# A change to a kernel

A Trainium2 kernel in Tile for eight cores. Each change is traced through the code before it is run; then its result is given, and at the end why.

## The inputs

From the reference program:

~~~python
D_MODEL = 1024
BATCH = 1
SEQ = 1024
DEPTH = 1
FOX_HEADS = 8
FOX_HEAD_DIM = 64
FOX_WIDTH = FOX_HEADS * FOX_HEAD_DIM
Q_BLOCK = 128
GLA_HEADS = 4
GLA_KEY_DIM = 64
GLA_VAL_DIM = 128
GLA_K_WIDTH = GLA_HEADS * GLA_KEY_DIM
GLA_V_WIDTH = GLA_HEADS * GLA_VAL_DIM
GLA_GATE_RANK = 16
GLA_TAU = 16.0
GLA_CHUNK = 64
POOL_WINDOWS = (2, 4, 8, 16)
POOL_GROUPS = len(POOL_WINDOWS)
POOL_GROUP_DIM = 128
POOL_WIDTH = POOL_GROUPS * POOL_GROUP_DIM
N_BRANCHES = 3
RMS_EPS = 1e-6
IN_SPLITS = (FOX_WIDTH, FOX_WIDTH, FOX_WIDTH, FOX_HEADS,
             GLA_K_WIDTH, GLA_K_WIDTH, GLA_V_WIDTH, GLA_GATE_RANK,
             POOL_WIDTH,
             FOX_WIDTH, GLA_V_WIDTH, POOL_WIDTH,
             N_BRANCHES * D_MODEL)
IN_WIDTH = sum(IN_SPLITS)
kernel_name = 'hybrid_fox_gla_pool_gated_block'
_drawn_inputs = setup_float32
def setup_float32(seed: int = 0) -> dict:
    key = jax.random.key(0)
    ks = jax.random.split(key, 18)
    f32 = jnp.float32
    def nrm(k, shape, std):
        return jax.random.normal(k, shape, f32) * std
    return {
        'x': nrm(ks[0], (BATCH, SEQ, D_MODEL), 1.0),
        'c': nrm(ks[1], (BATCH, D_MODEL), 1.0),
        'w_ada': nrm(ks[2], (DEPTH, D_MODEL, 3 * D_MODEL), 0.5 * D_MODEL ** -0.5),
        'b_ada': nrm(ks[3], (DEPTH, 3 * D_MODEL), 0.01),
        'g_pre': 1.0 + nrm(ks[4], (DEPTH, D_MODEL), 0.1),
        'g_post': 1.0 + nrm(ks[5], (DEPTH, D_MODEL), 0.1),
        'w_in': nrm(ks[6], (DEPTH, D_MODEL, IN_WIDTH), D_MODEL ** -0.5),
        'b_forget': 2.0 + nrm(ks[7], (DEPTH, FOX_HEADS), 0.5),
        'w_gla_gate': nrm(ks[8], (DEPTH, GLA_GATE_RANK, GLA_K_WIDTH), GLA_GATE_RANK ** -0.5),
        'b_gla_gate': nrm(ks[9], (DEPTH, GLA_K_WIDTH), 0.1),
        'g_gla_norm': 1.0 + nrm(ks[10], (DEPTH, GLA_V_WIDTH), 0.1),
        'w_pool': nrm(ks[11], (DEPTH, POOL_GROUPS, POOL_GROUP_DIM, POOL_GROUP_DIM), POOL_GROUP_DIM ** -0.5),
        'pool_scale': 1.0 + nrm(ks[12], (DEPTH, POOL_WIDTH), 0.1),
        'w_br_fox': nrm(ks[13], (DEPTH, FOX_WIDTH, D_MODEL), FOX_WIDTH ** -0.5),
        'w_br_gla': nrm(ks[14], (DEPTH, GLA_V_WIDTH, D_MODEL), GLA_V_WIDTH ** -0.5),
        'w_br_pool': nrm(ks[15], (DEPTH, POOL_WIDTH, D_MODEL), POOL_WIDTH ** -0.5),
        'w_out': nrm(ks[16], (DEPTH, D_MODEL, D_MODEL), D_MODEL ** -0.5),
    }
def setup_float32(seed=0):
    import zlib
    import numpy as np
    out = dict(_drawn_inputs(seed))
    spreads = {}
    factors = {'b_ada': 4.411, 'b_gla_gate': 5.77, 'g_gla_norm': 2.82, 'pool_scale': 3.156}
    for name, (base, spread) in spreads.items():
        noise = np.random.default_rng([zlib.crc32(name.encode()), seed]).standard_normal(out[name].shape)
        drawn = base * np.exp(spread * noise) if base else spread * noise
        out[name] = jnp.asarray(drawn.astype(out[name].dtype))
    for name, factor in factors.items():
        out[name] = (out[name] * factor).astype(out[name].dtype)
    return out
def setup_inputs():
    return {k: jnp.asarray(v).astype(jnp.bfloat16) for k, v in setup_float32(0).items()}
~~~

## The kernel

This version passes the check below.

~~~python
import numpy as np
import ml_dtypes
from contextlib import ExitStack
import concourse.bass as bass
from concourse import mybir
from concourse.libnrt import get_dma_mask_from_physical
from concourse.replica_groups import PhysicalAddress, logical_to_physical_core_id
BF = mybir.dt.bfloat16
F32 = mybir.dt.float32
ACTF = mybir.ActivationFunctionType
ALU = mybir.AluOpType
AX = mybir.AxisListType
GROUPS = [list(range(8))]
HEAD = ("core_a", "core_b")
ALLAX = ("core_a", "core_b", "hbm")
O_FQ, O_FK, O_FV, O_FF = 0, 512, 1024, 1536
O_GQ, O_GK, O_GV, O_LR = 1544, 1800, 2056, 2568
O_PU = 2584
O_ZF, O_ZG, O_ZP = 3096, 3608, 4120
O_M = 4632
def input_shard_spec():
    return {
        "x": (None, ALLAX, None),
        "w_ada": (None, None, ALLAX),
        "b_ada": (None, ALLAX),
        "b_forget": (None, ALLAX),
        "w_gla_gate": (None, None, HEAD),
        "b_gla_gate": (None, HEAD),
        "g_gla_norm": (None, HEAD),
        "w_pool": (None, HEAD, None, "hbm"),
        "pool_scale": (None, ALLAX),
    }
def _consts():
    idx = np.arange(128)
    ident = np.eye(128, dtype=np.float32)
    mask_s = np.where(idx[None, :] > idx[:, None], -1e30, 0.0)
    mask_t = mask_s.T
    tri = (idx[:, None] <= idx[None, :]).astype(np.float32)
    ones = np.ones((128, 128), np.float32)
    sel = np.zeros((128, 3, 128), np.float32)
    for k, r in enumerate((5, 6, 7)):
        sel[r, k, :] = 1.0
    cb = np.concatenate([ident, mask_s, mask_t, tri, ones, sel.reshape(128, 384)], axis=1)
    cf = np.concatenate([tri, ones, ident[:, :8]], axis=1)
    bands = np.zeros((4, 128, 2, 144), np.float32)
    for g, w in enumerate((2, 4, 8, 16)):
        tp = idx[:, None]
        t = np.arange(144)[None, :]
        win = ((t - w < tp) & (tp <= t)).astype(np.float32)
        eye = (tp == t).astype(np.float32)
        bands[g, :, 0] = win / np.minimum(t + 1, w) - eye
        bands[g, :, 1] = win / w - eye
    b16 = ml_dtypes.bfloat16
    return cb.astype(b16), cf.astype(np.float32), bands.reshape(4 * 128, 288).astype(b16)
def kernel(tc, ins, outs):
    nc = tc.nc
    out = outs[0]
    x, w_in = ins["x"], ins["w_in"]
    cb_np, cf_np, band_np = _consts()
    cb_d = nc.inline_tensor(cb_np, name="cb_const")
    cf_d = nc.inline_tensor(cf_np, name="cf_const")
    band_d = nc.inline_tensor(band_np, name="band_const")
    half_d = nc.inline_tensor(np.repeat(np.arange(2, dtype=np.float32), 64).reshape(128, 1), name="half_const")
    ET = mybir.EngineType
    V, A, G = nc.vector, nc.scalar, nc.gpsimd
    with (
        tc.sbuf_pool(name="const", bufs=1) as cp,
        tc.psum_pool(name="psm", bufs=8) as psm,
        ExitStack() as st,
    ):
        st.enter_context(tc.manual_schedule(engines={ET.Activation, ET.DVE, ET.PE, ET.SP, ET.Pool}))
        def small():
            return psm.tile([128, 512], F32, name="small")
        rows = cp.tile([8, 128], BF, name="rows")
        rows2 = cp.tile([11, 128], BF, name="rows2")
        cols = cp.tile([128, 8], BF, name="cols")
        cols2 = cp.tile([128, 11], BF, name="cols2")
        c_col, gpre, bada = cols[:], cols2[:, 0:8], cols2[:, 8:11]
        cb = cp.tile([128, 8 * 128], BF, name="cb")
        ident = cp.tile([128, 128], BF, name="ident")
        cf = cp.tile([128, 264], F32, name="cf")
        band = cp.tile([128, 2, 144], BF, name="band")
        bfor = cp.tile([128, 1], BF, name="bfor")
        bgla = cp.tile([128, 1], BF, name="bgla")
        ggla = cp.tile([128, 1], BF, name="ggla")
        pscale = cp.tile([64, 1], BF, name="pscale")
        wgate = cp.tile([16, 128], BF, name="wgate")
        wpool = cp.tile([128, 64], BF, name="wpool")
        halfc = cp.tile([64, 1], F32, name="halfc")
        ident = ident[:]
        mask_s = cb[:, 128:256]
        mask_t = cb[:, 256:384]
        tri = cb[:, 384:512]
        ones = cb[:, 512:640]
        wh = cp.tile([128, 8, 512], BF, name="wh")
        wn = cp.tile([128, 8, 273], BF, name="wn")
        hT = cp.tile([128, 8, 1024], BF, name="hT")
        hT_own = cp.tile([128, 8, 128], BF, name="hT_own")
        hT_half = cp.tile([128, 8, 512], BF, name="hT_half")
        nat = cp.tile([128, 8, 192], BF, name="nat")
        gvn = cp.tile([128, 4, 128], BF, name="gvn")
        lrn = cp.tile([128, 4, 16], BF, name="lrn")
        lrT = cp.tile([16, 512], BF, name="lrT")
        wbr = cp.tile([128, 3, 4, 1024], BF, name="wbr")
        oga = [cp.tile([128, 4, 128], BF, name=f"oga{b}") for b in range(3)]
        gall = cp.tile([128, 8, 128], BF, name="gall")
        og_src = cp.tile([128, 8, 128], BF, name="og_src")
        sall = cp.tile([64, 8, 128], F32, name="sall")
        macc = cp.tile([128, 8, 128], BF, name="macc")
        x_own = cp.tile([128, 1024], BF, name="x_own")
        wmp = st.enter_context(tc.sbuf_pool(name="wmp", bufs=3, reuse_waits="tile"))
        wp = st.enter_context(tc.sbuf_pool(name="work", bufs=1, reuse_waits="tile"))
        def f4(name):
            return wp.tile([128, 1024], F32, name=name, tag="f4", bufs=4)
        def tmp(name):
            return wp.tile([128, 1024], BF, name=name, tag="tmp", bufs=3)
        def big16(name):
            return wmp.tile([128, 8, 1024], BF, name=name, tag="big16")
        hr = big16("hr")[:].rearrange("p (a b) c -> p a (b c)", a=4).rearrange("p a (r f) -> p a r f", r=8)
        wpu = wp.tile([128, 8, 128], BF, name="wpu", tag="pn", bufs=4)
        wpuT = wp.tile([128, 8, 128], BF, name="wpuT", tag="pn", bufs=4)
        wada = wp.tile([128, 8, 384], BF, name="wada", tag="ada")
        gpost = wp.tile([128, 1024], BF, name="gpost")
        def wcols(dst, off, n):
            nc.sync.dma_start(
                out=dst,
                in_=w_in[0, :, bass.ds(off, n)].rearrange("(k p) c -> p k c", p=128),
                allow_slow_non_contiguous=True,
            )
        nc.sync.dma_start(out=x_own[:], in_=x[0])
        A.dma_start(out=ident, in_=cb_d[:, 0:128])
        G.dma_start(out=rows[0:8, :], in_=ins["c"][0, :].rearrange("(k p) -> k p", p=128))
        nc.sync.dma_start(out=wada[:], in_=ins["w_ada"][0].rearrange("(k p) c -> p k c", p=128))
        G.dma_start(out=rows2[0:8, :], in_=ins["g_pre"][0, :].rearrange("(k p) -> k p", p=128))
        G.dma_start(out=rows2[8:11, :], in_=ins["b_ada"][0, :].rearrange("(s p) -> s p", p=128))
        A.preload_act_table_set("natural_log_exp_and_others")
        eps = cp.tile([128, 1], F32, name="eps")
        wz = cp.tile([128, 512], BF, name="wz")
        modc = cp.tile([128, 8, 3], F32, name="modc")
        G.memset(eps[:], 1e-6)
        V.memset(wz[:], 0.0)
        cc1 = ExitStack()
        cc = cc1.enter_context(tc.collective(replica_groups=GROUPS, shared_outs=[modc[:]] + [hr[:, q] for q in range(4)], sems=5))
        pid = nc.partition_id()
        head = pid // 2
        half = pid % 2
        wcols(wh[:, :, 0:64], O_ZF + pid * 64, 64)
        wcols(wh[:, :, 64:128], O_ZP + pid * 64, 64)
        nc.sync.dma_start(out=wpool[:], in_=ins["w_pool"][0, 0])
        wcols(wpu[:], O_PU + head * 128, 128)
        e_c = cp.tile([128, 8], F32, name="e_c")
        r_c = cp.tile([128, 8], F32, name="r_c")
        sc = cp.tile([128, 8], BF, name="sc")
        mcol = cp.tile([128, 3], F32, name="mcol")
        acol = cp.tile([128, 8], F32, name="acol")
        ssq = cp.tile([128, 2], F32, name="ssq")
        ssq1 = cp.tile([128, 1], F32, name="ssq1")
        rstd = cp.tile([128, 1], F32, name="rstd")
        lnt = cp.tile([128, 1], F32, name="lnt")
        eps4 = cp.tile([128, 1], F32, name="eps4")
        modf = modc[:].rearrange("p r s -> p (r s)")
        def warm(n):
            for k in range(n):
                nc.tensor.matmul(small()[:], wz[:, 0:128], wz[:], start=True, stop=True)
        qa = wp.tile([128, 1024], BF, name="qa")
        ka = wp.tile([128, 1024], BF, name="ka")
        ff = cp.tile([128, 8], F32, name="ff")
        sgn = cp.tile([128, 1], F32, name="sgn")
        zer = cp.tile([128, 8], F32, name="zer")
        lfx = cp.tile([128, 8], F32, name="lfx")
        gsc = cp.tile([128, 1], F32, name="gsc")
        bglaf = cp.tile([128, 1], F32, name="bglaf")
        nbgla = cp.tile([128, 1], F32, name="nbgla")
        bforf = cp.tile([128, 1], F32, name="bforf")
        pscf = cp.tile([64, 1], F32, name="pscf")
        G.memset(sgn[0:64, :], -1.0 / 16)
        G.memset(sgn[64:128, :], 1.0 / 16)
        G.memset(zer[:], 0.0)
        G.memset(lfx[:], 0.0)
        G.memset(eps4[:], 4e-6)
        warm(7)
        junk = f4("junk")
        xn = wp.tile([128, 1024], BF, name="xn", tag="pn", bufs=4)
        xT = [cp.tile([128, 512], BF, name=f"xT{q}") for q in range(2)]
        A.activation(junk[:, 0:512], x_own[:, 0:512], ACTF.Square, accum_out=ssq[:, 0:1])
        V.scalar_tensor_tensor(junk[:, 512:1024], x_own[:, 512:1024], 1.0, x_own[:, 512:1024], ALU.mult, ALU.mult, accum_out=ssq[:, 1:2])
        V.tensor_tensor(ssq1[:], ssq[:, 0:1], ssq[:, 1:2], ALU.add)
        A.activation(lnt[:], ssq1[:], ACTF.Ln, scale=1.0 / 1024, bias=eps[:])
        A.activation(rstd[:], lnt[:], ACTF.Exp, scale=-0.5)
        p_c = psm.tile([128, 8], BF, name="small")
        nc.tensor.transpose(p_c[:], rows[:], ident[0:8, 0:8])
        V.tensor_copy(cols[:], p_c[:])
        A.activation(e_c[:], c_col, ACTF.Exp, scale=-1.0)
        V.tensor_scalar(xn[:], x_own[:], rstd[:], None, ALU.mult)
        p_t = [psm.tile([128, 4, 128], F32, name="small") for q in range(2)]
        for k in range(8):
            nc.tensor.matmul(p_t[k // 4][:, k % 4, :], xn[:, k * 128:(k + 1) * 128], ident, start=True, stop=True)
        V.tensor_copy(xT[0][:], p_t[0][:].rearrange("p k t -> p (k t)"))
        A.copy(xT[1][:], p_t[1][:].rearrange("p k t -> p (k t)"))
        V.tensor_scalar(e_c[:], e_c[:], 1.0, None, ALU.add)
        V.reciprocal(r_c[:], e_c[:])
        V.tensor_tensor(sc[:], r_c[:], c_col, ALU.mult)
        p_c2 = psm.tile([128, 11], BF, name="small")
        nc.tensor.transpose(p_c2[:], rows2[:], ident[0:11, 0:11])
        V.tensor_copy(cols2[:], p_c2[:])
        warm(1)
        psm_mod = small()
        for s in range(3):
            for k in range(8):
                nc.tensor.matmul(psm_mod[:, s:s + 1], wada[:, k, s * 128:(s + 1) * 128], sc[:, k:k + 1], start=(k == 0), stop=(k == 7))
        warm(3)
        V.tensor_tensor(mcol[:], psm_mod[:, 0:3], bada, ALU.add)
        inc = {}
        for q in (0, None, 1, 2, 3):
            if q is None:
                inc[4] = cc.remote_dma_broadcast_einops(modc[:], mcol[:], remote_sem=cc.sems[4], repeat="R p f -> S p R f")
            else:
                inc[q] = cc.remote_dma_broadcast_einops(hr[:, q], xT[q // 2][:, (q % 2) * 256:(q % 2 + 1) * 256], remote_sem=cc.sems[q], repeat="R p f -> S p R f")
        cc.wait_inc(cc.sems[4], inc[4], acquire=[modc[:]])
        for q in range(4):
            cc.wait_inc(cc.sems[q], inc[q], acquire=[hr[:, q]])
        cc1.close()
        cc2 = ExitStack()
        cc = cc2.enter_context(tc.collective(replica_groups=GROUPS, shared_outs=[sall[:], oga[0][:], oga[1][:], gall[:]], sems=4))
        p_w = [psm.tile([128, 4, 128], F32, name="small") for q in range(2)]
        for k in range(8):
            nc.tensor.matmul(p_w[k // 4][:, k % 4, :], wpu[:, k, :], ident, start=True, stop=True)
        V.tensor_copy(wpuT[:, 0:4, :], p_w[0][:])
        A.copy(wpuT[:, 4:8, :], p_w[1][:])
        warm(2)
        p_wp = small()
        for k in range(8):
            nc.tensor.matmul(p_wp[:, k * 64:(k + 1) * 64], wpuT[:, k, :], wpool[:], start=True, stop=True)
        A.copy(wn[:, :, 0:64], p_wp[:].rearrange("p (k c) -> p k c", k=8))
        wcols(wn[:, :, 64:128], O_FV + pid * 64, 64)
        wcols(wn[:, :, 128:129], O_FF + pid, 1)
        wcols(wh[:, :, 128:192], O_FQ + pid * 64, 64)
        wcols(wh[:, :, 192:256], O_FK + pid * 64, 64)
        nc.sync.dma_start(out=bfor[:], in_=ins["b_forget"][:, :].to_broadcast([128, 1]))
        wcols(wn[:, :, 257:273], O_LR, 16)
        wcols(wn[:, :, 129:257], O_GV + head * 128, 128)
        nc.sync.dma_start(out=wgate[:, 0:64], in_=ins["w_gla_gate"][0])
        nc.sync.dma_start(out=wgate[:, 64:128], in_=ins["w_gla_gate"][0])
        nc.sync.dma_start(out=bgla[0:64, :], in_=ins["b_gla_gate"][0, :].unsqueeze(1))
        nc.sync.dma_start(out=bgla[64:128, :], in_=ins["b_gla_gate"][0, :].unsqueeze(1))
        nc.sync.dma_start(out=cf[:], in_=cf_d[:])
        nc.sync.dma_start(out=cb[:], in_=cb_d[:])
        wcols(wh[:, :, 256:320], O_GQ + head * 64, 64)
        wcols(wh[:, :, 320:384], O_GK + head * 64, 64)
        wcols(wh[:, :, 384:512], O_ZG + head * 128, 128)
        landed = []
        scr = cp.tile([1, 32], BF, name="scr")
        def big_load(dst, src, probe):
            n = len(landed)
            if n >= 3:
                nc.sync.dma_start(out=scr[0:1, n:n + 1], in_=landed[n - 3])
            nc.sync.dma_start(out=dst, in_=src)
            landed.append(probe)
        wms = {}
        def load_wm(b):
            wms[b] = big16("wm")
            c0 = O_M + (2, 0, 1)[b] * 1024
            for k in range(0, 8, 2):
                big_load(wms[b][:, k:k + 2, :], w_in[0, k * 128:(k + 2) * 128, c0:c0 + 1024].rearrange("(k p) c -> p k c", p=128), wms[b][0:1, k, 0:1])
        load_wm(0)
        nc.sync.dma_start(out=band[:], in_=band_d[bass.ds(head * 128, 128), :].rearrange("p (a b) -> p a b", a=2))
        nc.sync.dma_start(out=pscale[:], in_=ins["pool_scale"][0, :].unsqueeze(1))
        nc.sync.dma_start(out=ggla[:], in_=ins["g_gla_norm"][0, :].unsqueeze(1))
        nc.sync.dma_start(out=halfc[:], in_=half_d[bass.ds(half * 64, 64), :])
        load_wm(1)
        load_wm(2)
        big_load(gpost[:], ins["g_post"][:, :].to_broadcast([128, 1024]), gpost[0:1, 0:1])
        for b in range(3):
            w = ins[("w_br_pool", "w_br_fox", "w_br_gla")[b]][0].rearrange("(j p) d -> p j d" if b == 2 else "(p j) d -> p j d", j=4)
            for j in range(0, 4, 2):
                big_load(wbr[:, b, j:j + 2], w[:, j:j + 2], wbr[0:1, b, j, 0:1])
        V.scalar_tensor_tensor(acol[:], modf[:, 8:16], 1.0, gpre, ALU.add, ALU.mult)
        for k in range(8):
            src = hr[:, k // 2, :, (k % 2) * 128:(k % 2 + 1) * 128]
            dst = hT[:, k, :].rearrange("p (r t) -> p r t", r=8)
            if k in (3,):
                A.activation(dst, src, ACTF.Identity, scale=acol[:, k:k + 1], bias=modf[:, k:k + 1])
            else:
                V.tensor_scalar(dst, src, acol[:, k:k + 1], modf[:, k:k + 1], ALU.mult, ALU.add)
        gcol = cp.tile([128, 8], BF, name="gcol")
        G.tensor_copy(gcol[:], modf[:, 16:24])
        for k in range(8):
            G.tensor_copy(hT_half[:, k, :], hT[:, k, bass.ds(half * 512, 512)])
        V.tensor_copy(hT_own[:], hT[:, :, bass.ds(pid * 128, 128)])
        G.tensor_copy(bforf[:], bfor[:])
        G.memset(qa[64:96, :], 0.0)
        G.memset(qa[64:66, :], 1.0)
        G.memset(ka[64:96, :], 0.0)
        G.memset(nat[:, :, 128:192], 1.0)
        G.memset(og_src[:], 0.0)
        G.tensor_copy(bglaf[:], bgla[:])
        G.tensor_scalar(nbgla[:], bgla[:], -1.0, None, ALU.mult)
        G.tensor_copy(pscf[:], pscale[:])
        G.tensor_copy(gsc[:], ggla[:])
        def proj(c0, c1, h, src=None):
            ps = small()
            for k in range(8):
                mv = hT[:, k, h * 512:(h + 1) * 512] if src is None else src[:, k, :]
                nc.tensor.matmul(ps[0:c1 - c0, :], wh[:, k, c0:c1], mv, start=(k == 0), stop=(k == 7))
            return ps
        p_z = [small(), small()]
        for k in range(8):
            for h in range(2):
                nc.tensor.matmul(p_z[h][:], wh[:, k, 0:128], hT[:, k, h * 512:(h + 1) * 512], start=(k == 0), stop=(k == 7))
        szp = wp.tile([64, 1024], BF, name="szp")[:]
        szf = wp.tile([64, 1024], BF, name="szf")[:]
        A.preload_act_table_set("silu_and_others")
        for h in range(2):
            A.activation(szp[:, h * 512:(h + 1) * 512], p_z[h][64:128, :], ACTF.Silu)
            A.activation(szf[:, h * 512:(h + 1) * 512], p_z[h][0:64, :], ACTF.Silu)
        A.preload_act_table_set("natural_log_exp_and_others")
        gg = wp.tile([128, 1024], F32, name="gg")
        for h in range(2):
            hs = slice(h * 512, (h + 1) * 512)
            pg = small()
            for k in range(4):
                nc.tensor.matmul(pg[:, k * 128:(k + 1) * 128], gcol[:, 4 * h + k:4 * h + k + 1].to_broadcast([128, 128]), ident, start=True, stop=True)
            V.tensor_copy(gg[:, hs], pg[:])
        def nat_pair(t):
            ps = small()
            for i in range(2):
                for k in range(8):
                    nc.tensor.matmul(ps[:, i * 129:(i + 1) * 129], hT[:, k, (t + i) * 128:(t + i + 1) * 128], wn[:, k, 0:129], start=(k == 0), stop=(k == 7))
            psv = ps[:, 0:258].rearrange("p (i c) -> p i c", i=2)
            V.tensor_copy(ff[:, t:t + 2], psv[:, :, 128])
            A.copy(nat[:, t:t + 2, 0:128], psv[:, :, 0:128])
        def gv_pair(t):
            ps = small()
            for i in range(2):
                for k in range(8):
                    nc.tensor.matmul(ps[:, i * 144:(i + 1) * 144], hT_half[:, k, (t + i) * 128:(t + i + 1) * 128], wn[:, k, 129:273], start=(k == 0), stop=(k == 7))
            psv = ps[:, 0:288].rearrange("p (i c) -> p i c", i=2)
            V.tensor_copy(lrn[:, t:t + 2, :], psv[:, :, 128:144])
            A.copy(gvn[:, t:t + 2, :], psv[:, :, 0:128])
        fill_ps = {}
        tg = wp.tile([128, 3, 8, 128], BF, name="tg", tag="ada")
        def fill_mm(b, q, es=range(4)):
            if 0 in es:
                fill_ps[b, q] = small()
            ps = fill_ps[b, q]
            for e in es:
                col = (q * 4 + e) * 128
                for k in range(8):
                    nc.tensor.matmul(ps[:, e * 128:(e + 1) * 128], wms[b][:, k, col:col + 128], hT_own[:, k, :], start=(k == 0), stop=(k == 7))
        def fill_out(b, q, eng=None):
            dst, src = tg[:, b, q * 4:(q + 1) * 4, :], fill_ps[b, q][:].rearrange("p (a b) -> p a b", a=4)
            if eng is A:
                A.copy(dst, src)
            else:
                V.tensor_copy(dst, src)
        fqk_ps = {}
        def fqk_mm(h, ks):
            if 0 in ks:
                fqk_ps[h] = small()
            for k in ks:
                nc.tensor.matmul(fqk_ps[h][:], wh[:, k, 128:256], hT[:, k, h * 512:(h + 1) * 512], start=(k == 0), stop=(k == 7))
        def fqk(h, ks=range(8)):
            hs = slice(h * 512, (h + 1) * 512)
            fqk_mm(h, ks)
            p_fqk = fqk_ps[h]
            if h == 0:
                V.tensor_scalar(qa[0:64, hs], p_fqk[0:64, :], 0.125, None, ALU.mult)
                V.tensor_copy(ka[0:64, hs], p_fqk[64:128, :])
            else:
                A.mul(qa[0:64, hs], p_fqk[0:64, :], 0.125)
                A.copy(ka[0:64, hs], p_fqk[64:128, :])
        for t in range(0, 8, 2):
            nat_pair(t)
        fa = cp.tile([128, 8], F32, name="fa")
        fm = cp.tile([128, 8], F32, name="fm")
        lf = cp.tile([128, 8], F32, name="lf")
        A.activation(fa[:], ff[:], ACTF.Abs, bias=bforf[:])
        A.activation(fa[:], fa[:], ACTF.Exp, scale=-1.0)
        A.activation(fa[:], fa[:], ACTF.Ln, bias=1.0)
        V.tensor_scalar(fm[:], ff[:], bforf[:], 0.0, ALU.add, ALU.min)
        V.tensor_tensor(lf[:], fm[:], fa[:], ALU.subtract)
        V.tensor_tensor_scan(lfx[:, 1:8], lf[:, 0:7], zer[:, 0:7], 0.0, ALU.add, ALU.add)
        gv_pair(0)
        gv_pair(2)
        p_f = small()
        nc.tensor.matmul(p_f[:, 0:8], cf[:, 0:128], lf[:], start=True, stop=False)
        nc.tensor.matmul(p_f[:, 0:8], cf[:, 128:256], lfx[:], start=False, stop=True)
        fqk_mm(0, range(0, 2))
        hl = cp.tile([128, 8, 2], BF, name="hl")
        V.tensor_scalar(hl[:, :, 0], p_f[:, 0:8], -1.0, None, ALU.mult)
        V.scalar_tensor_tensor(hl[:, :, 1], p_f[:, 0:8], -1.0, hl[:, :, 0], ALU.mult, ALU.subtract)
        p_lr = psm.tile([16, 4, 128], BF, name="small")
        for c in range(4):
            nc.tensor.transpose(p_lr[:, c, :], lrn[:, c, :], ident)
        fqk_mm(0, range(2, 4))
        V.tensor_copy(lrT[:], p_lr[:].rearrange("p c t -> p (c t)"))
        nm = cp.tile([128, 8], F32, name="nm")
        nm2 = cp.tile([128, 4, 2], F32, name="nm2")
        s_ps = {}
        pn = {}
        ptp = {}
        pT = [wp.tile([128, i + 1, 128], BF, name=f"pT{i}") for i in range(8)]
        def s_pass(i):
            w = (i + 1) * 128
            s_ps[i] = []
            for hh, h in enumerate(range(0, w, 512)):
                ps = small()
                e = min(w, h + 512)
                diag = e == w
                nc.tensor.matmul(ps[:, 0:e - h], qa[0:66, i * 128:(i + 1) * 128], ka[0:66, h:e], start=True, stop=not diag, skip_group_check=True)
                if diag:
                    nc.tensor.matmul(ps[:, w - 128 - h:w - h], ident, mask_s, start=False, stop=True, skip_group_check=True)
                s_ps[i].append((ps, h, e))
        def s_max(i):
            for hh, (ps, h, e) in enumerate(s_ps[i]):
                dst = nm[:, i:i + 1] if i < 4 else nm2[:, i - 4, hh:hh + 1]
                V.tensor_reduce(dst, ps[:, 0:e - h], AX.X, ALU.max, negate=True)
            if i >= 4:
                V.tensor_tensor(nm[:, i:i + 1], nm2[:, i - 4, 0:1], nm2[:, i - 4, 1:2], ALU.min)
        def s_exp(i):
            pn[i] = wp.tile([128, 1024], BF, name="pn", tag="pn", bufs=4)
            for ps, h, e in s_ps[i]:
                A.activation(pn[i][:, h:e], ps[:, 0:e - h], ACTF.Exp, bias=nm[:, i:i + 1])
        def p_trans(i):
            ptp[i] = psm.tile([128, 8, 128], BF, name="small")
            for j in range(i + 1):
                nc.tensor.transpose(ptp[i][:, j, :], pn[i][:, j * 128:(j + 1) * 128], ident)
        def p_evac(i, eng=None):
            if eng is A:
                A.copy(pT[i][:], ptp[i][:, 0:i + 1, :])
            else:
                V.tensor_copy(pT[i][:], ptp[i][:, 0:i + 1, :])
        for h in range(2):
            p_hl = small()
            for i in range(4):
                nc.tensor.matmul(p_hl[0:2, i * 128:(i + 1) * 128], hl[:, 4 * h + i, :], ident, start=True, stop=True)
            A.copy(ka[64:66, h * 512:(h + 1) * 512], p_hl[0:2, :])
        p_gl = small()
        nc.tensor.matmul(p_gl[:], wgate[:], lrT[:], start=True, stop=True)
        ga = f4("ga")[:, 0:512]
        gm = f4("gm")[:, 0:512]
        A.activation(ga, p_gl[:], ACTF.Abs, bias=bglaf[:])
        A.activation(gm, p_gl[:], ACTF.Relu, scale=-1.0, bias=nbgla[:])
        A.activation(ga, ga, ACTF.Exp, scale=-1.0)
        A.activation(ga, ga, ACTF.Ln, bias=1.0)
        fqk(0, range(4, 8))
        p_qk = proj(256, 384, 0, hT_half)
        cum = f4("cum")[:, 0:512].rearrange("p (a b) -> p a b", a=4)
        V.tensor_tensor_scan(cum.rearrange("p a b -> p (a b)"), gm, ga, 0.0, ALU.add, ALU.add)
        rel = f4("rel")[:, 0:512].rearrange("p (a b) -> p a b", a=4)
        relf = rel.rearrange("p a b -> p (a b)")
        V.tensor_tensor(rel, cum, cum[:, :, 63:64].to_broadcast([128, 4, 128]), ALU.subtract)
        V.tensor_scalar(relf, relf, -1280.0, 1280.0, ALU.max, ALU.min)
        dif = cp.tile([64, 4, 4], F32, name="dif")
        dec = cp.tile([64, 4, 4], F32, name="dec")
        last = cum[0:64, :, 127]
        mid = cum[0:64, :, 63]
        G.tensor_copy(dif[:, 0, 0:1], cum[0:64, 0, 127:128])
        G.tensor_tensor(dif[:, 0, 1:4], cum[0:64, 1:4, 127], cum[0:64, 0:3, 127], ALU.subtract)
        G.tensor_tensor(dif[:, 1, :], last, mid, ALU.subtract)
        G.tensor_copy(dif[:, 2, 0:1], cum[0:64, 0, 63:64])
        G.tensor_tensor(dif[:, 2, 1:4], cum[0:64, 1:4, 63], cum[0:64, 0:3, 127], ALU.subtract)
        G.tensor_copy(dif[:, 3, :], mid)
        for i in range(4):
            s_pass(i)
            s_max(i)
        A.activation(relf, relf, ACTF.Exp, scale=sgn[:])
        for i in range(2):
            s_exp(i)
        A.activation(dec[:], dif[:], ACTF.Exp, scale=-1.0 / 16)
        qq = wp.tile([64, 512], BF, name="qq")
        kk = wp.tile([64, 512], BF, name="kk")
        V.tensor_tensor(kk[:], p_qk[64:128, :], relf[64:128, :], ALU.mult)
        fqk(1)
        V.scalar_tensor_tensor(qq[:], p_qk[0:64, :], 0.125, relf[0:64, :], ALU.mult, ALU.mult)
        for i in range(2, 4):
            s_exp(i)
        p_zg = proj(384, 512, 0, hT_half)
        zgr = wp.tile([128, 512], BF, name="zgr")
        A.copy(zgr[:], p_zg[:])
        p_kt = psm.tile([128, 4, 64], BF, name="small")
        for c in range(4):
            nc.tensor.transpose(p_kt[:, c, :], kk[:, c * 128:(c + 1) * 128], cb[0:64, 0:64])
        kkn = wp.tile([128, 4, 64], BF, name="kkn")
        V.tensor_copy(kkn[:], p_kt[:])
        for i in range(2):
            p_trans(i)
            p_evac(i)
        s_pass(4)
        s_max(4)
        s_exp(4)
        for i in range(2, 4):
            p_trans(i)
            p_evac(i)
        s_pass(5)
        s_max(5)
        s_exp(5)
        p_u = small()
        for c in range(4):
            nc.tensor.matmul(p_u[0:64, c * 128:(c + 1) * 128], kkn[:, c, :], gvn[:, c, :], start=True, stop=True)
        fill_mm(0, 0, (0, 1))
        p_trans(4)
        s_pass(6)
        ub = f4("ub")[0:64, 0:512].rearrange("p (a b) -> p a b", a=4)
        V.tensor_tensor(ub, p_u[0:64, :].rearrange("p (a b) -> p a b", a=4), dec[:, 1, :].unsqueeze(2).to_broadcast([64, 4, 128]), ALU.mult)
        s_max(6)
        p_evac(4)
        op_s = tmp("op_s")[0:64, :]
        for h in range(2):
            p_d = small()
            for i in range(4 * h, 4 * h + 4):
                o = (i % 4) * 128
                nc.tensor.matmul(p_d[0:64, o:o + 128], nat[:, i, 0:64], band[:, min(i, 1), 0:128], start=(o == 0), stop=True, skip_group_check=True)
                if i:
                    nc.tensor.matmul(p_d[0:64, o:o + 16], nat[:, i - 1, 0:64], band[:, min(i - 1, 1), 128:144], start=False, stop=True, skip_group_check=True)
            A.activation(op_s[:, h * 512:(h + 1) * 512], p_d[0:64, :], ACTF.Identity, scale=pscf[:])
        s_exp(6)
        fill_mm(0, 0, (2, 3))
        fill_out(0, 0, A)
        p_trans(5)
        s_pass(7)
        s_max(7)
        s_exp(7)
        for c in range(1, 4):
            V.scalar_tensor_tensor(ub[:, c, :], ub[:, c - 1, :], dec[:, 0, c:c + 1], ub[:, c, :], ALU.mult, ALU.add)
        inc_s = cc.remote_dma_broadcast_einops(sall[:], ub[:, 3, :], remote_sem=cc.sems[3], repeat="R p f -> S p R f")
        p_evac(5)
        p_sc = small()
        for c in range(4):
            nc.tensor.matmul(p_sc[:, c * 128:(c + 1) * 128], kk[:, c * 128:(c + 1) * 128], qq[:, c * 128:(c + 1) * 128], start=True, stop=True)
        p_trans(6)
        p_evac(6)
        rl = f4("rl")
        rl0 = f4("rl0")[0:64, :]
        ft1 = tmp("ft1")[0:64, :]
        def pv(h):
            hs = slice(h * 512, (h + 1) * 512)
            p_pv = small()
            for i in range(4 * h, 4 * h + 4):
                o = (i % 4) * 128
                for j in range(i + 1):
                    nc.tensor.matmul(p_pv[:, o:o + 128], nat[:, j, 64:192], pT[i][:, j, :], start=(j == 0), stop=(j == i))
            A.activation(rl[64:128, hs], p_pv[64:128, :], ACTF.Ln)
            A.activation(rl0[:, hs], rl[64:128, hs], ACTF.Exp, scale=-1.0)
            return p_pv
        def pv_out(h, p_pv):
            hs = slice(h * 512, (h + 1) * 512)
            V.tensor_tensor(ft1[:, hs], p_pv[0:64, :], rl0[:, hs], ALU.mult)
        p_pv0 = pv(0)
        p_trans(7)
        p_evac(7)
        scm = tmp("scm")[:, 0:512].rearrange("p (a b) -> p a b", a=4)
        V.tensor_tensor(scm, p_sc[:].rearrange("p (a b) -> p a b", a=4), tri.unsqueeze(1).to_broadcast([128, 4, 128]), ALU.mult)
        sb = wp.tile([64, 3, 128], BF, name="sb")
        V.tensor_tensor(sb[:], ub[:, 0:3, :], dec[:, 2, 1:4].unsqueeze(2).to_broadcast([64, 3, 128]), ALU.mult)
        V.tensor_tensor(szp, op_s, szp, ALU.mult)
        pat = dict(rearrange="R (p j) (S t) -> S (R p) j t", sizes={"j": 4, "t": 128})
        inc_p = cc.remote_dma_broadcast_einops(oga[0][:], szp, remote_sem=cc.sems[0], **pat)
        cc.wait_inc(cc.sems[3], inc_s, acquire=[sall[:]])
        G.tensor_tensor(gg[:], gg[:], gpost[:], ALU.mult)
        sin = cp.tile([64, 1, 128], F32, name="sin")
        sin3 = wp.tile([64, 4, 128], BF, name="sin3")
        V.tensor_scalar(sin[:], sall[:, bass.ds(head * 2, 1), :], halfc[:], None, ALU.mult)
        V.tensor_tensor(sin3[:], sin[:].to_broadcast([64, 4, 128]), dec[:, 3, :].unsqueeze(2).to_broadcast([64, 4, 128]), ALU.mult)
        pv_out(0, p_pv0)
        fill_mm(0, 1)
        wout = big16("wout")
        for h in range(2):
            for k in range(0, 8, 4):
                big_load(wout[:, k:k + 4, h * 512:(h + 1) * 512], ins["w_out"][0, k * 128:(k + 4) * 128, h * 512:(h + 1) * 512].rearrange("(k p) d -> p k d", p=128), wout[0:1, k, h * 512:h * 512 + 1])
        fill_out(0, 1)
        pv_out(1, pv(1))
        V.tensor_tensor(szf, ft1, szf, ALU.mult)
        inc_f = cc.remote_dma_broadcast_einops(oga[1][:], szf, remote_sem=cc.sems[1], **pat)
        p_og = small()
        for c in range(4):
            nc.tensor.matmul(p_og[:, c * 128:(c + 1) * 128], gvn[:, c, :], scm[:, c, :], start=(c == 0), stop=False, skip_group_check=True)
        for c in range(1, 4):
            nc.tensor.matmul(p_og[:, c * 128:(c + 1) * 128], sb[:, c - 1, :], qq[:, c * 128:(c + 1) * 128], start=False, stop=False, skip_group_check=True)
        for c in range(4):
            nc.tensor.matmul(p_og[:, c * 128:(c + 1) * 128], sin3[:, c, :], qq[:, c * 128:(c + 1) * 128], start=False, stop=True, skip_group_check=True)
        osq = tmp("osq")[:, 0:512]
        grs = f4("grs")[:, 0:512]
        gt1 = tmp("gt1")[:, 0:512]
        A.activation(osq, p_og[:], ACTF.Square)
        fill_mm(1, 0)
        fill_out(1, 0)
        p_ss = small()
        nc.tensor.matmul(p_ss[:], ones, osq, start=True, stop=True)
        A.activation(grs, p_ss[:], ACTF.Ln, scale=1.0 / 128, bias=eps[:])
        A.activation(grs, grs, ACTF.Exp, scale=-0.5)
        V.scalar_tensor_tensor(gt1, p_og[:], gsc[:], grs, ALU.mult, ALU.mult)
        fill_mm(1, 1)
        fill_out(1, 1)
        A.preload_act_table_set("silu_and_others")
        A.activation(zgr[:], zgr[:], ACTF.Silu)
        V.tensor_tensor(og_src[:, bass.ds(half * 4, 4), :], gt1.rearrange("p (c t) -> p c t", c=4), zgr[:].rearrange("p (c t) -> p c t", c=4), ALU.mult)
        inc_g = cc.remote_dma_broadcast_einops(gall[:], og_src[:].rearrange("p s t -> p (s t)"), remote_sem=cc.sems[2], rearrange="R p (S t) -> S p R t", sizes={"t": 128})
        cc.wait_inc(cc.sems[0], inc_p, acquire=[oga[0][:]])
        cc.wait_inc(cc.sems[1], inc_f, acquire=[oga[1][:]])
        cc.wait_inc(cc.sems[2], inc_g, acquire=[gall[:]])
        cc2.close()
        G.tensor_copy(oga[2][:].unsqueeze(1), gall[:].rearrange("p (h u) t -> p u h t", u=2)[:, bass.ds(pid // 4, 1), :, :])
        A.activation(tg[:, 0], tg[:, 0], ACTF.Tanh, scale=0.5)
        A.activation(tg[:, 1], tg[:, 1], ACTF.Tanh, scale=0.5)
        fill_mm(2, 0)
        fill_out(2, 0)
        fill_mm(2, 1)
        fill_out(2, 1)
        A.activation(tg[:, 2], tg[:, 2], ACTF.Tanh, scale=0.5)
        A.preload_act_table_set("natural_log_exp_and_others")
        ytmp = tmp("ytmp")[:].rearrange("p (a b) -> p a b", a=8)
        for q in range(2):
            for b in range(3):
                ps = small()
                for e in range(4):
                    dt = q * 4 + e
                    for j in range(4):
                        nc.tensor.matmul(ps[:, e * 128:(e + 1) * 128], wbr[:, b, j, dt * 128:(dt + 1) * 128], oga[b][:, j, :], start=(j == 0), stop=(j == 3))
                sl = slice(q * 4, q * 4 + 4)
                dst = macc if b == 0 else ytmp
                V.scalar_tensor_tensor(dst[:, sl, :], tg[:, b, sl, :], 1.0, ps[:].rearrange("p (a b) -> p a b", a=4), ALU.add, ALU.mult)
                if b:
                    V.tensor_tensor(macc[:, sl, :], ytmp[:, sl, :], macc[:, sl, :], ALU.add)
        mT = macc
        oss = cp.tile([128, 3], F32, name="oss")
        os1 = cp.tile([128, 1], F32, name="os1")
        ors = cp.tile([128, 1], F32, name="ors")
        junk2 = wp.tile([128, 512], BF, name="junk2")
        ft = f4("ft")
        p_out = [small() for q in range(3)]
        cuts = [(0, 512), (512, 896), (896, 1024)]
        for q, ks in ((0, range(4)), (1, range(4)), (0, range(4, 8)), (1, range(4, 8)), (2, range(8))):
            a, e = cuts[q]
            for k in ks:
                nc.tensor.matmul(p_out[q][:, 0:e - a], mT[:, k, :], wout[:, k, a:e], start=(k == 0), stop=(k == 7))
        for q, (a, e) in enumerate(cuts):
            A.activation(junk2[:, 0:e - a], p_out[q][:, 0:e - a], ACTF.Square, scale=1.0 / 32, accum_out=oss[:, q:q + 1])
            if q < 2:
                V.tensor_tensor(ft[:, a:e], p_out[q][:, 0:e - a], gg[:, a:e], ALU.mult)
        V.tensor_scalar(os1[:], oss[:, 0:1], oss[:, 1:2], eps4[:], ALU.add, ALU.add)
        A.activation(ors[:], oss[:, 2:3], ACTF.Ln, bias=os1[:])
        A.activation(ors[:], ors[:], ACTF.Exp, scale=-0.5)
        V.tensor_tensor(ft[:, 896:1024], p_out[2][:, 0:128], gg[:, 896:1024], ALU.mult)
        fin = wp.tile([128, 1024], BF, name="fin")
        for q in range(4):
            qs = slice(q * 256, (q + 1) * 256)
            V.scalar_tensor_tensor(fin[:, qs], ft[:, qs], ors[:], x_own[:, qs], ALU.mult, ALU.add)
        every = big16("every")
        pieces = [(0, 64, 0, 256), (64, 128, 0, 256), (0, 128, 256, 512), (0, 128, 512, 768), (0, 128, 768, 1024)]
        with tc.collective(replica_groups=GROUPS, shared_outs=[every[:]], sems=len(pieces)) as cc:
            recv = cc.sems
            for arm in tc.SwitchCoreId([ET.Pool, ET.SP], n=128):
                rank = arm.logical % 8
                base = arm.logical - rank
                home = [PhysicalAddress.from_phys(logical_to_physical_core_id(base + r, arm.node_id_4), node_id=arm.node_id_4) for r in range(8)]
                masks = [get_dma_mask_from_physical(home[r].phys, home[0].phys) for r in range(8)]
                total = sum(bin(m).count("1") for m in masks[1:])
                if rank == 0:
                    cc.wait_entry_barrier(synchronizes=[every[:]])
                    nc.sync.dma_start(out=out[0, 0:128, 0:512], in_=fin[:, 0:512])
                    nc.sync.dma_start(out=out[0, 0:128, 512:1024], in_=fin[:, 512:1024])
                for q, (p0, p1, c0, c1) in enumerate(pieces):
                    if rank:
                        cc.remote_dma(every[p0:p1, rank, c0:c1], fin[p0:p1, c0:c1], remote_sem=recv[q], pid=home[0].pnc, routing_id=home[0].rid, dma_engine_mask=masks[rank])
                    else:
                        cc.wait_inc(recv[q], total, acquire=[every[p0:p1, 1:8, c0:c1]])
                        nc.sync.dma_start(out=out[0, 128:1024, c0:c1].rearrange("(r p) d -> p r d", p=128)[p0:p1], in_=every[p0:p1, 1:8, c0:c1])
~~~

## The check

Each version is built for the chip and then run in the instruction-level simulator with its race detector on. The run must end, and the outputs must be finite and agree with the reference within bounds. A version can fail by a data race, a semaphore race, a deadlock, NaN or inf, wrong values, a read of memory that it has not written, or a refusal by the build. The simulator fills memory that was never written with NaN and refuses most reads of bytes that still belong to an earlier tile. Tile gives a tile its slot at its first write; tiles of one tag take their slots in the order in which the code first writes them, while other ready work may be reordered; a deadlock over slots is found when the kernel is built. The race detector takes semaphore waits and drains, with what follows from them, as order. Queue order serves between TensorE's matmuls and transposes, except in the row-tile case below; on another engine it does not order a compute instruction's write after an earlier compute instruction's read, whatever the distance. It also counts as data races, when nothing orders them, two engines on one PSUM bank and 32-partition quadrant, reads included; two matmuls from different row tiles of one tiling mode into one bank and quadrant; and two Pool instructions in which different Q7 cores both read or both write the same 16 partitions, the cores being counted from each operand's start partition. A wait on an engine's compute instruction covers its earlier compute instructions. Most reads of SBUF or PSUM bytes last written under another tensor's name are refused, padding included.

## Change 1, to the kernel above

~~~diff
--- before.py
+++ after.py
@@ -37,11 +37,7 @@
     mask_t = mask_s.T
     tri = (idx[:, None] <= idx[None, :]).astype(np.float32)
     ones = np.ones((128, 128), np.float32)
-    sel = np.zeros((128, 3, 128), np.float32)
-    for k, r in enumerate((5, 6, 7)):
-        sel[r, k, :] = 1.0
-    cb = np.concatenate([ident, mask_s, mask_t, tri, ones, sel.reshape(128, 384)], axis=1)
-    cf = np.concatenate([tri, ones, ident[:, :8]], axis=1)
+    cb = np.concatenate([ident, mask_s, mask_t, tri, ones], axis=1)
     bands = np.zeros((4, 128, 2, 144), np.float32)
     for g, w in enumerate((2, 4, 8, 16)):
         tp = idx[:, None]
@@ -51,14 +47,13 @@
         bands[g, :, 0] = win / np.minimum(t + 1, w) - eye
         bands[g, :, 1] = win / w - eye
     b16 = ml_dtypes.bfloat16
-    return cb.astype(b16), cf.astype(np.float32), bands.reshape(4 * 128, 288).astype(b16)
+    return cb.astype(b16), bands.reshape(4 * 128, 288).astype(b16)
 def kernel(tc, ins, outs):
     nc = tc.nc
     out = outs[0]
     x, w_in = ins["x"], ins["w_in"]
-    cb_np, cf_np, band_np = _consts()
+    cb_np, band_np = _consts()
     cb_d = nc.inline_tensor(cb_np, name="cb_const")
-    cf_d = nc.inline_tensor(cf_np, name="cf_const")
     band_d = nc.inline_tensor(band_np, name="band_const")
     half_d = nc.inline_tensor(np.repeat(np.arange(2, dtype=np.float32), 64).reshape(128, 1), name="half_const")
     ET = mybir.EngineType
@@ -76,9 +71,8 @@
         cols = cp.tile([128, 8], BF, name="cols")
         cols2 = cp.tile([128, 11], BF, name="cols2")
         c_col, gpre, bada = cols[:], cols2[:, 0:8], cols2[:, 8:11]
-        cb = cp.tile([128, 8 * 128], BF, name="cb")
+        cb = cp.tile([128, 5 * 128], BF, name="cb")
         ident = cp.tile([128, 128], BF, name="ident")
-        cf = cp.tile([128, 264], F32, name="cf")
         band = cp.tile([128, 2, 144], BF, name="band")
         bfor = cp.tile([128, 1], BF, name="bfor")
         bgla = cp.tile([128, 1], BF, name="bgla")
@@ -167,7 +161,9 @@
         ff = cp.tile([128, 8], F32, name="ff")
         sgn = cp.tile([128, 1], F32, name="sgn")
         zer = cp.tile([128, 8], F32, name="zer")
-        lfx = cp.tile([128, 8], F32, name="lfx")
+        lfw = cp.tile([128, 2, 8], F32, name="lfw")
+        lfb = cp.tile([128, 3, 2, 8], BF, name="lfb")
+        lf, lfx = lfw[:, 0, :], lfw[:, 1, :]
         gsc = cp.tile([128, 1], F32, name="gsc")
         bglaf = cp.tile([128, 1], F32, name="bglaf")
         nbgla = cp.tile([128, 1], F32, name="nbgla")
@@ -176,7 +172,7 @@
         G.memset(sgn[0:64, :], -1.0 / 16)
         G.memset(sgn[64:128, :], 1.0 / 16)
         G.memset(zer[:], 0.0)
-        G.memset(lfx[:], 0.0)
+        G.memset(lfw[:], 0.0)
         G.memset(eps4[:], 4e-6)
         warm(7)
         junk = f4("junk")
@@ -203,7 +199,7 @@
         p_c2 = psm.tile([128, 11], BF, name="small")
         nc.tensor.transpose(p_c2[:], rows2[:], ident[0:11, 0:11])
         V.tensor_copy(cols2[:], p_c2[:])
-        warm(1)
+        warm(2)
         psm_mod = small()
         for s in range(3):
             for k in range(8):
@@ -243,7 +239,6 @@
         nc.sync.dma_start(out=wgate[:, 64:128], in_=ins["w_gla_gate"][0])
         nc.sync.dma_start(out=bgla[0:64, :], in_=ins["b_gla_gate"][0, :].unsqueeze(1))
         nc.sync.dma_start(out=bgla[64:128, :], in_=ins["b_gla_gate"][0, :].unsqueeze(1))
-        nc.sync.dma_start(out=cf[:], in_=cf_d[:])
         nc.sync.dma_start(out=cb[:], in_=cb_d[:])
         wcols(wh[:, :, 256:320], O_GQ + head * 64, 64)
         wcols(wh[:, :, 320:384], O_GK + head * 64, 64)
@@ -373,18 +368,23 @@
             nat_pair(t)
         fa = cp.tile([128, 8], F32, name="fa")
         fm = cp.tile([128, 8], F32, name="fm")
-        lf = cp.tile([128, 8], F32, name="lf")
         A.activation(fa[:], ff[:], ACTF.Abs, bias=bforf[:])
         A.activation(fa[:], fa[:], ACTF.Exp, scale=-1.0)
         A.activation(fa[:], fa[:], ACTF.Ln, bias=1.0)
         V.tensor_scalar(fm[:], ff[:], bforf[:], 0.0, ALU.add, ALU.min)
-        V.tensor_tensor(lf[:], fm[:], fa[:], ALU.subtract)
-        V.tensor_tensor_scan(lfx[:, 1:8], lf[:, 0:7], zer[:, 0:7], 0.0, ALU.add, ALU.add)
+        V.tensor_tensor(lf, fm[:], fa[:], ALU.subtract)
+        V.tensor_tensor_scan(lfw[:, 1, 1:8], lfw[:, 0, 0:7], zer[:, 0:7], 0.0, ALU.add, ALU.add)
+        V.tensor_copy(lfb[:, 0], lfw[:])
+        V.tensor_tensor(lfw[:], lfw[:], lfb[:, 0], ALU.subtract)
+        V.tensor_copy(lfb[:, 1], lfw[:])
+        V.tensor_tensor(lfb[:, 2], lfw[:], lfb[:, 1], ALU.subtract)
         gv_pair(0)
         gv_pair(2)
         p_f = small()
-        nc.tensor.matmul(p_f[:, 0:8], cf[:, 0:128], lf[:], start=True, stop=False)
-        nc.tensor.matmul(p_f[:, 0:8], cf[:, 128:256], lfx[:], start=False, stop=True)
+        for k in range(3):
+            nc.tensor.matmul(p_f[:, 0:8], tri, lfb[:, k, 0, :], start=(k == 0), stop=False)
+        for k in range(3):
+            nc.tensor.matmul(p_f[:, 0:8], ones, lfb[:, k, 1, :], start=False, stop=(k == 2))
         fqk_mm(0, range(0, 2))
         hl = cp.tile([128, 8, 2], BF, name="hl")
         V.tensor_scalar(hl[:, :, 0], p_f[:, 0:8], -1.0, None, ALU.mult)
@@ -547,6 +547,7 @@
             hs = slice(h * 512, (h + 1) * 512)
             V.tensor_tensor(ft1[:, hs], p_pv[0:64, :], rl0[:, hs], ALU.mult)
         p_pv0 = pv(0)
+        fill_mm(0, 1, (0,))
         p_trans(7)
         p_evac(7)
         scm = tmp("scm")[:, 0:512].rearrange("p (a b) -> p a b", a=4)
@@ -563,7 +564,7 @@
         V.tensor_scalar(sin[:], sall[:, bass.ds(head * 2, 1), :], halfc[:], None, ALU.mult)
         V.tensor_tensor(sin3[:], sin[:].to_broadcast([64, 4, 128]), dec[:, 3, :].unsqueeze(2).to_broadcast([64, 4, 128]), ALU.mult)
         pv_out(0, p_pv0)
-        fill_mm(0, 1)
+        fill_mm(0, 1, (1, 2, 3))
         wout = big16("wout")
         for h in range(2):
             for k in range(0, 8, 4):
@@ -636,11 +637,11 @@
                 nc.tensor.matmul(p_out[q][:, 0:e - a], mT[:, k, :], wout[:, k, a:e], start=(k == 0), stop=(k == 7))
         for q, (a, e) in enumerate(cuts):
             A.activation(junk2[:, 0:e - a], p_out[q][:, 0:e - a], ACTF.Square, scale=1.0 / 32, accum_out=oss[:, q:q + 1])
-            if q < 2:
-                V.tensor_tensor(ft[:, a:e], p_out[q][:, 0:e - a], gg[:, a:e], ALU.mult)
+        V.tensor_tensor(ft[:, 0:512], p_out[0][:, 0:512], gg[:, 0:512], ALU.mult)
         V.tensor_scalar(os1[:], oss[:, 0:1], oss[:, 1:2], eps4[:], ALU.add, ALU.add)
         A.activation(ors[:], oss[:, 2:3], ACTF.Ln, bias=os1[:])
         A.activation(ors[:], ors[:], ACTF.Exp, scale=-0.5)
+        V.tensor_tensor(ft[:, 512:896], p_out[1][:, 0:384], gg[:, 512:896], ALU.mult)
         V.tensor_tensor(ft[:, 896:1024], p_out[2][:, 0:128], gg[:, 896:1024], ALU.mult)
         fin = wp.tile([128, 1024], BF, name="fin")
         for q in range(4):
~~~

### Trace

**1. The diff, hunk by hunk.**
- `_consts`: drops `sel` and the fp32 array `cf`; the `cb` array is now 640 columns, and two values are returned instead of three.
- `kernel` head: unpacks two values; `cf_d` is gone.
- Const tiles: `cb` goes from 1024 to 640 columns; `cf` [128, 264] F32 is gone.
- `lfx` tile replaced by `lfw` [128, 2, 8] F32 and `lfb` [128, 3, 2, 8] BF; `lf`, `lfx` become views of `lfw`.
- `G.memset(lfw[:], 0.0)` replaces the memset of `lfx`.
- `warm(1)` becomes `warm(2)`: one more PSUM tile of tag `small`.
- The DMA into `cf` is removed.
- `lf` tile removed; four V instructions added for a three-way bf16 split; two fp32 matmuls into `p_f` become six bf16 ones.
- `fill_mm(0, 1)` is split: part `(0,)` after `pv(0)`, parts `(1, 2, 3)` at the old place.
- Tail: the V products on `p_out[0]` and `p_out[1]` move out of the loop over `cuts`.

**2. Constants.** Does any reader want a dropped column? `ident`, `mask_s`, `mask_t`, `tri` and `ones` make 5·128 = 640 columns. The views are `cb[:, 128:256]`, `[256:384]`, `[384:512]`, `[512:640]`, and one use of `cb[0:64, 0:64]`. Nothing indexes 640 or above. `cb_d[:, 0:128]` still holds the identity. `cf` had its two readers in the `p_f` matmuls, and both are replaced. `nc.sync.dma_start(out=cb[:], in_=cb_d[:])` has equal shapes [128, 640]. Constant storage shrinks: `cb` loses 768 bytes per partition and `cf` 1056, against roughly 160 bytes for the new pair.

**3. Who writes `lfw` and `lfb` before each read?** The Pool memset writes all 16 columns on 128 partitions. V then writes `lf`, that is `lfw[:, 0, :]`, from `fm` and `fa`. The scan writes `lfw[:, 1, 1:8]` from `lfw[:, 0, 0:7]`; column `lfw[:, 1, 0]` keeps zero, the exclusive prefix for block 0. `V.tensor_copy(lfb[:, 0], lfw[:])` therefore reads 16 written columns. `lfb[:, 1]` comes from the second copy, `lfb[:, 2]` from the last subtract. All three planes are written under the name `lfb` before the matmuls. The new write of `lf` over the Pool memset is a cross-engine write after write in one named tile, which Tile tracks.

**4. The in-place subtract.** `V.tensor_tensor(lfw[:], lfw[:], lfb[:, 0], ALU.subtract)` writes what the scan and the copy read. Can the write pass an earlier read? The subtract also reads `lfb[:, 0]`, the output of that copy, so it has to wait for the copy, and a wait on an engine's compute instruction covers its earlier compute instructions, here the scan. Within the instruction the output coincides element for element with in0, with no shift. The Trainium skill's VectorE page warns that DRAIN alone does not make a same-engine read-after-write safe; here each link is a tracked tile dependency for which Tile emits the semaphore. Inputs all start at partition 0, so the different-quadrant hazard is absent. fp32 with bf16 input is converted on load.

**5. Values of the split.** Plane 0 is the value rounded to 8 significant bits; the remainder is exact in fp32; plane 1 takes 8 more, plane 2 the rest. Three planes carry about 24 bits, so the sum is fp32-like. `tri` and `ones` are 0 and 1, exact in bf16. Is the orientation kept? The old stationary was `cf[:, 0:128]` = `tri`, same untransposed array, and `cf[:, 128:256]` = ones. Plane index 0 of the third axis is `lf`, index 1 is `lfx`, so `tri` meets `lfb[:, k, 0, :]` and `ones` meets `lfb[:, k, 1, :]`. Both pairings match the old ones.

**6. Accumulation flags in `p_f`.** The first matmul, k=0 of `tri`, has `start=True`; k=1 and 2 have `start=False`; the three with `ones` have `start=False`, and the last has `stop=True`. One clear, five adds, over columns 0:8. Nothing else is issued into that bank in between: `fqk_mm(0, range(0, 2))` follows and uses another tile. Moving shape [128, 8], stationary [128, 128], output [128, 8] fp32: legal, and both operands are bf16.

**7. Does the new need for `cb` block PE?** `p_f` now waits for the `cb` load, queued on SP before `load_wm(0)`. Ahead of it are only loads into const tiles that have no earlier on-chip readers. No wait in SP before it depends on the matmuls of `p_f`. The removed `cf` load had only its own two readers, so no wait is orphaned.

**8. `warm(2)`.** The extra tile is written by one matmul from `wz` (memset by V) and never read, so it is free on completion. Live around it are at most `p_t[0]`, `p_t[1]`, `p_c`, `p_c2` and warm tiles, below eight; the evacuations of `p_t` need only earlier PE work. No cycle.

**9. `fill_mm` split.** With `es=(0,)`, `0 in es` allocates `fill_ps[0, 1]`; with `(1, 2, 3)` it reuses it, and columns 128:512 are added. Each `e` begins with `start=(k == 0)`, which clears the bank's bits but not data; column groups 0:128 is complete by then. `fill_out(0, 1)` reads all 512 columns after both calls. The operands `wms[0]` and `hT_own` were already used by `fill_mm(0, 0, ...)`, whose k loop spans all eight slices.

Slots: order is now `p_d0, p_d1, ptp5, s7a, s7b, p_sc, ptp6, p_pv0, fill01, ptp7, p_pv1`. Eight back from `fill01` is `p_d0`, freed by the `op_s` activation; eight back from `ptp7` is `p_d1`, likewise. Open at `ptp7` are `p_sc`, `p_pv0`, `fill01`, `ptp7`: four. Later, eight after `fill01` comes the tile of `fill_mm(2, 0)` (`ptp7, p_pv1, p_og, fill10, p_ss, fill11` lie between, then two more at most), long after `fill_out(0, 1)`. That V read waits only on PE work issued before it. No deadlock.

**10. Tail.** A squares `p_out[0..2]` in order. V multiplies `p_out[0]`, computes `os1`, then multiplies `p_out[1]` and `p_out[2]`. Could A and V read one bank together? Each V read is traced after A's read of the same tile, and Tile serializes any same-bank pair of two engines within a tensor. `os1` needs `oss` columns 0 and 1, written by A before; `ors` on A needs `os1`; V's `os1` waits on nothing later in A. `ft` is covered by 0:512, 512:896, 896:1024 before `fin` reads it.

**11. Weighing.** No fault was found. The riskiest new access is the in-place rewrite of `lfw` after the copy and scan read it; the subtract's own need of `lfb[:, 0]` closes it. Next is the longer-lived `fill_ps[0, 1]`, closed by the slot count of four in step 9. The forecast is that the version should pass.

Verdict before the run: it passes the check (chance of passing: 93 in 100).

### Result

The version passed the check.

## Why change 1 passed

A near version read memory that it had not written, or went out of bounds:

~~~text
concourse.bass_interp.WorkerFailure: Worker process crashed during simulation: 2 (exit code 1), 3 (exit code 1), 5 (exit code 1), 6 (exit code 1), 7 (exit code 1), 8 (exit code 1)
Worker 2 raised RuntimeError: Attempt to read data for sbuf tensor os1_1263 (id: 127) accessed memory that's uninitialized
(The other workers' errors are in this exception's `raised`, and on stderr.)
~~~

From that version to this one:

~~~diff
--- before.py
+++ after.py
@@ -638,8 +638,8 @@
         for q, (a, e) in enumerate(cuts):
             A.activation(junk2[:, 0:e - a], p_out[q][:, 0:e - a], ACTF.Square, scale=1.0 / 32, accum_out=oss[:, q:q + 1])
+        V.tensor_tensor(ft[:, 0:512], p_out[0][:, 0:512], gg[:, 0:512], ALU.mult)
+        V.tensor_scalar(os1[:], oss[:, 0:1], oss[:, 1:2], eps4[:], ALU.add, ALU.add)
         A.activation(ors[:], oss[:, 2:3], ACTF.Ln, bias=os1[:])
         A.activation(ors[:], ors[:], ACTF.Exp, scale=-0.5)
-        V.tensor_tensor(ft[:, 0:512], p_out[0][:, 0:512], gg[:, 0:512], ALU.mult)
-        V.tensor_scalar(os1[:], oss[:, 0:1], oss[:, 1:2], eps4[:], ALU.add, ALU.add)
         V.tensor_tensor(ft[:, 512:896], p_out[1][:, 0:384], gg[:, 512:896], ALU.mult)
         V.tensor_tensor(ft[:, 896:1024], p_out[2][:, 0:128], gg[:, 896:1024], ALU.mult)
~~~

The write of `os1` could most easily have broken. It must stand in the code above its only reader, and it does: `V.tensor_scalar(os1[:], oss[:, 0:1], oss[:, 1:2], eps4[:], ALU.add, ALU.add)` comes before `A.activation(ors[:], oss[:, 2:3], ACTF.Ln, bias=os1[:])`. Tile records read-after-write from the access history as the code is traced, so the V write is ordered before the A read.

In the near version the two V lines stood below both `ors` activations. When the Ln was traced, `os1` had no writer, so no wait could be made. The message fits: the read of `os1_1263` "accessed memory that's uninitialized". `os1` comes from the `bufs=1` const pool, and nothing else writes it. Across two engines a later line can at most give a write-after-read.

The change itself moves the products on `p_out[0]` and `p_out[1]` around this line but leaves the line above the Ln. The new split tile is safe for the same reason: the memset, `lf`, the scan and the copies are written above their readers, and every `lfb` plane is filled before the `p_f` matmuls.

The deciding rule is code order, from Tile's dependency tracking. The message confirms the missing write.

On a chip. No chip run of this version is shown, and a pass in the simulator leaves that open.

The trace in hindsight. The forecast was right. Step 10 carries it: V "computes `os1`" from `oss` and "`ors` on A needs `os1`". It does not say that the write stands above the read, which is the point the near version breaks, and step 11 ranks `lfw` as riskiest instead.

Step 7 is false in "only loads into const tiles": `wada` and `wpu`, from the pool `wp`, are loaded on the same queue before `cb`. They are first users of their tags, so no wait follows.

Step 9 is false in "eight after `fill01` comes the tile of `fill_mm(2, 0)`": that tile is seventh, and `fill_mm(2, 1)` is eighth. Both come after `fill_out(0, 1)`.

The pass settles the slot doubt at the build, and the bank doubt in the simulator only.

To carry over. When a tail is reordered between two engines under Tile, check for each small operand, such as a `bias=` column, that its writing line still stands above its reading line, since a reader traced first gets no dependency on the writer.
